# A change to a kernel

A Trainium2 kernel in Tile. Each change is traced through the code before it is run; then its result is given, and at the end why.

## The inputs

From the reference program:

~~~python
D_MODEL = 2048
BATCH = 1
SEQ = 256
DEPTH = 1
D_MIX = D_MODEL
GMLP_WIDTH = D_MIX // 2
GMLP_GROUP = 128
GMLP_HEADS = GMLP_WIDTH // GMLP_GROUP
CHUNK = 128
V_HEAD = 128
MLA_WIDTH = D_MIX - GMLP_WIDTH
MLA_HEADS = MLA_WIDTH // V_HEAD
QK_NOPE = 128
QK_ROPE = 64
Q_RANK = D_MODEL // 4
KV_RANK = D_MODEL // 8
IN_COLS = 2 * GMLP_WIDTH + Q_RANK + KV_RANK + QK_ROPE
D_FF = ((8 * D_MODEL // 3 + 255) // 256) * 256
Q_BLOCK = 128
ROPE_THETA = 10000.0
EPS = 1e-6
N_MOD = 9
kernel_name = "hybrid_gmlp_mla_macaron_adaln_encoder"
_first_inputs = setup_inputs
_narrow_inputs = setup_inputs
~~~

The reference program's inputs, by name, type and shape:

~~~text
x: float32 [1, 256, 2048]
c: float32 [1, 2048]
positions: int32 [1, 256]
w_ada: float32 [1, 2048, 18432]
b_ada: float32 [1, 18432]
ffn1_norm: float32 [1, 2048]
ffn1_w_gate: float32 [1, 2048, 5632]
ffn1_w_up: float32 [1, 2048, 5632]
ffn1_w_down: float32 [1, 5632, 2048]
mix_norm: float32 [1, 2048]
w_in: float32 [1, 2048, 2880]
gmlp_v_norm: float32 [1, 1024]
gmlp_w_s: float32 [1, 8, 128, 128]
gmlp_b_s: float32 [1, 8, 128]
q_lat_norm: float32 [1, 512]
w_uq: float32 [1, 512, 1536]
kv_lat_norm: float32 [1, 256]
w_ukv: float32 [1, 256, 2048]
q_nope_norm: float32 [1, 128]
q_rope_norm: float32 [1, 64]
k_nope_norm: float32 [1, 128]
k_rope_norm: float32 [1, 64]
out_norm_gmlp: float32 [1, 1024]
out_norm_mla: float32 [1, 1024]
w_out: float32 [1, 2048, 2048]
ffn2_norm: float32 [1, 2048]
ffn2_w_gate: float32 [1, 2048, 5632]
ffn2_w_up: float32 [1, 2048, 5632]
ffn2_w_down: float32 [1, 5632, 2048]
final_norm: float32 [1, 2048]
~~~

## The kernel

This version passes the check below.

~~~python
import math
from contextlib import ExitStack
import concourse.bass as bass
import concourse.tile as tile
from concourse import mybir
from concourse._compat import with_exitstack
F32 = mybir.dt.float32
F32R = mybir.dt.float32r
I32 = mybir.dt.int32
AF = mybir.ActivationFunctionType
ALU = mybir.AluOpType
AX = mybir.AxisListType
PSUM = bass.MemoryType.PSUM
P = 128
D = 2048
T = 256
KT = D // P
FF = 5632
NPG = 22
HALF_PG = 11
FK = 22
GROUPS = (3, 3, 3, 3, 4)
PASSES = ((0, 1), (2,), (3,))
EARLY = 4 * len(PASSES[0])
ADA_UP1 = (3,) * 11
ADA_DOWN1 = (1,) * 12 + (0,) * 4
ADA_MIX = {"ckv": (1, 1, 1, 1), "v0": (1, 1, 1, 0), "v1": (1, 1, 0, 1), "u0": (1, 1, 1, 0), "u1": (1, 1, 1, 0),
           "outA": (0, 0, 1, 1, 1, 0, 0, 0), "outM": (0,) * 8}
HEADS = 8
EPS = 1e-6
SCALE = (128 + 64) ** -0.5
SH1, SC1, G1, SH2, SC2, G2, SH3, SC3, G3 = range(9)
COLS = {}
_at = 0
for _name, _n in (
    ("b_ada", 144), ("ffn1_norm", 16), ("mix_norm", 16), ("ffn2_norm", 16), ("final_norm", 16),
    ("q_lat_norm", 4), ("kv_lat_norm", 2), ("q_nope_norm", 1), ("k_nope_norm", 1),
    ("out_norm_gmlp", 8), ("out_norm_mla", 8), ("b_s", 8), ("q_rope_norm", 64), ("k_rope_norm", 64),
    ("inv_freq", 64), ("ident", 128), ("c", 16),
):
    COLS[_name] = (_at, _n)
    _at += _n
NCST = _at
def _parts(value, bits, n):
    out = []
    for _ in range(n - 1):
        e = math.floor(math.log2(value))
        q = 2.0 ** (e - bits + 1)
        part = math.floor(value / q) * q
        out.append(part)
        value -= part
    out.append(value)
    return out
TWO_PI_PARTS = _parts(2.0 * math.pi, 11, 4)
@with_exitstack
def encoder_layer(ctx: ExitStack, tc: tile.TileContext, xT, pos, cst, vnorm, w_ada, gu1k, gu1, dn1,
                  win_a, win_b, wuq, wukv, w_sT, wout, gu2, dn2, outT, *gu1g):
    nc = tc.nc
    dve, act, pe, pool, sync = nc.vector, nc.scalar, nc.tensor, nc.gpsimd, nc.sync
    const = ctx.enter_context(tc.tile_pool(name="const", bufs=1))
    rawp = ctx.enter_context(tc.tile_pool(name="rawp", bufs=5))
    splitp = ctx.enter_context(tc.tile_pool(name="splitp", bufs=4))
    nslot = ctx.enter_context(tc.tile_pool(name="nslot", bufs=1))
    tmp = ctx.enter_context(tc.tile_pool(name="tmp", bufs=2))
    psum = ctx.enter_context(tc.tile_pool(name="psum", bufs=4, space=PSUM))
    h = const.tile([P, KT, T], F32, name="h")
    cs = const.tile([P, NCST], F32, name="cs")
    cb = const.tile([P, D], F32, name="cb")
    mods = const.tile([P, 9, KT], F32, name="mods")
    stats = const.tile([P, 192], F32, name="stats")
    ones_d = const.tile([P, 1], F32, name="ones_d")
    ones_w = const.tile([P, 1], F32, name="ones_w")
    half_m = const.tile([P, 16], F32, name="half_m")
    cosn = const.tile([P, 2, 32], F32, name="cosn")
    sinn = const.tile([P, 2, 32], F32, name="sinn")
    def col(name, a=0, b=None):
        s, n = COLS[name]
        return cs[:, s + a : s + (n if b is None else b)]
    ident = col("ident")
    b_ada = col("b_ada").rearrange("p (m d) -> p m d", m=9)
    sync.dma_start(cs, cst)
    for q in range(4):
        sync.dma_start(h[:, 4 * q : 4 * q + 4], xT[:, 4 * q : 4 * q + 4])
    pool.memset(ones_d, 1.0 / D)
    pool.memset(ones_w, 2.0 / D)
    pool.memset(half_m, -0.5)
    mark = {"stat": 0, "dve": None, "act": None}
    def stat(n):
        at = mark["stat"]
        mark["stat"] = at + n
        return stats[:, at : at + n]
    def bank(tag, name):
        return psum.tile([P, 512], F32, tag=tag, name=name)
    def mm(out, w, x, start, stop):
        return pe.matmul(out, w, x, start=start, stop=stop, skip_group_check=True)
    def mod_col(m, d, pieces=1, pinned=False):
        w = rawp.tile([P, D], F32, tag="raw", name=f"ada{m}_{d}")
        sync.dma_start(w, w_ada[m, d])
        def product():
            acc = mods[:, m, d : d + 1]
            for i in range(pieces):
                sl = slice(i * D // pieces, (i + 1) * D // pieces)
                dve.tensor_tensor_reduce(out=w[:, sl], in0=w[:, sl], in1=cb[:, sl], scale=0.5,
                                         scalar=acc if i else 0.0, op0=ALU.mult, op1=ALU.add, accum_out=acc)
        if pinned:
            with tc.issue_after(mark["dve"].ins):
                product()
        else:
            product()
    def mod_end(m, d0, d1, kind, gain=None):
        v = mods[:, m, d0:d1]
        dve.tensor_tensor(v, v, b_ada[:, m, d0:d1], op=ALU.add)
        if kind == "scale":
            dve.scalar_tensor_tensor(v, v, 1.0, col(gain, d0, d1), op0=ALU.add, op1=ALU.mult)
        elif kind == "gate":
            dve.tensor_scalar(v, v, 0.25, None, op0=ALU.mult)
    plan = []
    for m, kind, gain, d0, d1 in ((SC2, "scale", "mix_norm", 0, KT), (SH2, "shift", None, 0, KT),
                                  (G2, "plain", None, 0, KT), (SC3, "scale", "ffn2_norm", 0, EARLY),
                                  (SH3, "shift", None, 0, EARLY)):
        plan += [(m, d, (m, d0, d1, kind, gain) if d == d1 - 1 else None) for d in range(d0, d1)]
    def ada(n, pieces=1):
        for _ in range(min(n, len(plan))):
            m, d, end = plan.pop(0)
            mod_col(m, d, pieces, True)
            if end:
                mod_end(*end)
    def split(src, n=D, cut=D // 2):
        raw = rawp.tile([P, D], F32, tag="raw", name="raw")
        sync.dma_start(raw[:, :n], src)
        out = []
        for a, b in ((0, cut), (cut, n)):
            hi = splitp.tile([P, D // 2], F32R, tag="hi", name="whi")[:, : b - a]
            lo = splitp.tile([P, D // 2], F32R, tag="lo", name="wlo")[:, : b - a]
            mark["act"] = act.copy(hi, raw[:, a:b])
            mark["dve"] = dve.tensor_tensor(lo, raw[:, a:b], hi.bitcast(F32), op=ALU.subtract)
            out.append((hi, lo))
        return out
    def rstd(ss, n):
        r = stat(n)
        dve.tensor_scalar(ss, ss, EPS, None, op0=ALU.add)
        pool.tensor_tensor(r, ss, half_m[:, :n], op=ALU.pow)
        return r
    class RowNorm:
        def __init__(self, tiles):
            self.acc = tmp.tile([P, T], F32, tag="acc", name="acc")
            self.last = tiles - 1
        def add(self, d, src):
            if d == 0:
                act.activation(self.acc, src, AF.Square)
                return
            sq = tmp.tile([P, T], F32, tag="sq", name="sq")
            act.activation(sq, src, AF.Square)
            if d == self.last:
                self.sq = sq
            else:
                dve.tensor_tensor(self.acc, self.acc, sq, op=ALU.add)
        def done(self, weight):
            ps = bank("aux", "ps_ss")
            for src, first in ((self.acc, True), (self.sq, False)):
                for t in range(2):
                    mm(ps[:, t : t + 1], src[:, t * P : t * P + P], weight, first and t == 0, not first)
            return spread(ps)
    def spread(ps):
        ss = stat(2)
        dve.tensor_scalar(ss, ps[:, 0:2], EPS, None, op0=ALU.add)
        r = stat(2)
        pool.tensor_tensor(r, ss, half_m[:, :2], op=ALU.pow)
        rb = bank("aux", "ps_rb")
        for t in range(2):
            pe.transpose(rb[:, t * P : t * P + P], r[:, t : t + 1].to_broadcast([P, P]), ident)
        return rb[:, :T]
    def new_n():
        return (nslot.tile([P, KT, T], F32R, tag="nh", name="nh"), nslot.tile([P, KT, T], F32R, tag="nl", name="nl"))
    def make_n(n, rb, d, sh, gs):
        nr = tmp.tile([P, T], F32, tag="nr", name="nr")
        s = mods[:, sh, d : d + 1]
        hi, lo = n[0][:, d], n[1][:, d]
        dve.scalar_tensor_tensor(nr, h[:, d], mods[:, gs, d : d + 1], rb, op0=ALU.mult, op1=ALU.mult)
        act.activation(hi, nr, AF.Identity, bias=s)
        dve.scalar_tensor_tensor(lo, nr, s, hi.bitcast(F32), op0=ALU.add, op1=ALU.subtract)
    def acc_of(banks, f):
        return banks[f // 2][:, (f % 2) * T : (f % 2) * T + T]
    def gu_chunk(w, banks, n, kt0, nk, first, last):
        kts = [range(kt0, kt0 + (nk + 1) // 2), range(kt0 + (nk + 1) // 2, kt0 + nk)]
        for (whi, wlo), ks in zip(w, kts):
            hi, lo = (x.rearrange("p (k f c) -> p k f c", k=len(ks), f=4) for x in (whi, wlo))
            for k, kt in enumerate(ks):
                for f in range(4):
                    o = acc_of(banks, f)
                    mm(o, hi[:, k, f], n[0][:, kt], first and kt == kt0 and f % 2 == 0, False)
                    mm(o, hi[:, k, f], n[1][:, kt], False, False)
            for k, kt in enumerate(ks):
                for f in range(4):
                    mm(acc_of(banks, f), lo[:, k, f], n[0][:, kt], False, last and kt == kt0 + nk - 1)
    def swiglu(ftmp, src, slot):
        g, u = src[:, :T], src[:, T:]
        th = ftmp.tile([P, T], F32, tag="th", name="th")
        s = ftmp.tile([P, T], F32, tag="sg", name="sg")
        a = ftmp.tile([P, T], F32, tag="a", name="a")
        act.activation(th, g, AF.Tanh, scale=0.5)
        dve.scalar_tensor_tensor(s, th, 1.0, g, op0=ALU.add, op1=ALU.mult)
        dve.tensor_tensor(a, s, u, op=ALU.mult)
        act.copy(slot[:, 0], a)
        dve.tensor_tensor(slot[:, 1], a, slot[:, 0].bitcast(F32), op=ALU.subtract)
    def ffn(gu, dn, n, gate, ada_pg, ada_dn, lead, groups, prep, norm, before_down=None):
        with tc.tile_pool(name="actp", bufs=1) as actp, tc.tile_pool(name="ftmp", bufs=2) as ftmp:
            def tag(pg):
                return "acc" if pg % 2 == 0 else "aux"
            def finish(pg, banks, slots):
                for j in range(2):
                    f = pg * 2 + j
                    slot = actp.tile([P, 2, T], F32R, tag=f"a{f % FK}", name=f"s{f}")
                    swiglu(ftmp, banks[j], slot)
                    slots.append(slot)
            def keep_part(part, pg, banks):
                for j in range(2):
                    f = pg * 2 + j
                    part[f] = actp.tile([P, 512], F32, tag=f"a{f % FK}", name=f"p{f}")
                    act.copy(part[f], banks[j])
            def take_part(part, pg, banks):
                for j in range(2):
                    act.copy(banks[j], part[pg * 2 + j])
            def in_passes(slots):
                part = {}
                for kgs in PASSES:
                    for pg in range(HALF_PG):
                        banks = [bank(tag(pg), "gu") for _ in range(2)]
                        for kg in kgs:
                            prep(kg, pg)
                            w = split(gu[pg, kg])
                            if kg and kg == kgs[0]:
                                take_part(part, pg, banks)
                            gu_chunk(w, banks, n, kg * 4, 4, kg == 0, kg == 3)
                        if kgs[-1] == 3:
                            finish(pg, banks, slots)
                        else:
                            keep_part(part, pg, banks)
            def grouped(slots):
                part = {}
                banks = [bank(tag(pg), "gu") for pg in range(4) for _ in range(2)]
                for kt in range(GROUPS[0]):
                    scale_n = prep(0, kt)
                    w = split(lead[kt])
                    scale_n()
                    for half in range(2):
                        hi, lo = (x.rearrange("p (f c) -> p f c", f=8) for x in w[half])
                        for f in range(8):
                            o = acc_of(banks, half * 8 + f)
                            mm(o, hi[:, f], n[0][:, kt], kt == 0 and f % 2 == 0, False)
                            mm(o, hi[:, f], n[1][:, kt], False, False)
                        for f in range(8):
                            mm(acc_of(banks, half * 8 + f), lo[:, f], n[0][:, kt], False, kt == GROUPS[0] - 1)
                todo = []
                kt0 = 0
                for kg, nk in enumerate(GROUPS):
                    cuts = [0, nk] if nk <= 4 else [0, (nk + 1) // 2, nk]
                    for pg in range(0 if kg else 4, HALF_PG):
                        todo += [(kg, kt0, pg, a, b) for a, b in zip(cuts, cuts[1:])]
                    kt0 += nk
                def load(kg, kt0, pg, a, b):
                    if a == 0:
                        prep(kg, pg)
                    return split(groups[kg][pg][:, a * 512 : b * 512], (b - a) * 512, (b - a + 1) // 2 * 512)
                w = load(*todo[0])
                for pg in range(4):
                    keep_part(part, pg, banks[2 * pg : 2 * pg + 2])
                for i, (kg, kt0, pg, a, b) in enumerate(todo):
                    if a == 0:
                        banks = [bank(tag(pg), "gu") for _ in range(2)]
                        if kg:
                            take_part(part, pg, banks)
                    gu_chunk(w, banks, n, kt0 + a, b - a, kg == 0 and a == 0, b == GROUPS[kg])
                    if i + 1 < len(todo):
                        w = load(*todo[i + 1])
                    if b == GROUPS[kg]:
                        if kg < len(GROUPS) - 1:
                            keep_part(part, pg, banks)
                        else:
                            finish(pg, banks, slots)
            for half in range(2):
                pgs = range(half * HALF_PG, half * HALF_PG + HALF_PG)
                slots = []
                if half == 0:
                    (grouped if lead is not None else in_passes)(slots)
                else:
                    for i, pg in enumerate(pgs):
                        banks = [bank(tag(pg), "gu") for _ in range(2)]
                        for kg in range(4):
                            w = split(gu[pg - (HALF_PG if lead is not None else 0), kg])
                            if kg < ada_pg[half][i]:
                                ada(1)
                            gu_chunk(w, banks, n, kg * 4, 4, kg == 0, kg == 3)
                        finish(pg, banks, slots)
                for d in range(KT):
                    if half == 0 and before_down:
                        before_down(d)
                    o = bank("acc" if d % 2 else "aux", "dn")[:, :T]
                    for c2 in range(2):
                        w = split(dn[half, d, c2], 11 * P, 6 * P)
                        if c2 < ada_dn[half][d]:
                            ada(1)
                        for part_, k0 in ((0, 0), (1, 6)):
                            hi, lo = (x.rearrange("p (k c) -> p k c", c=P) for x in w[part_])
                            ks = range(6 if part_ == 0 else 5)
                            for k in ks:
                                a = slots[c2 * 11 + k0 + k]
                                mm(o, hi[:, k], a[:, 0], c2 == 0 and part_ == 0 and k == 0, False)
                                mm(o, hi[:, k], a[:, 1], False, False)
                            for k in ks:
                                mm(o, lo[:, k], slots[c2 * 11 + k0 + k][:, 0], False, c2 == 1 and k0 + k == 10)
                    dve.scalar_tensor_tensor(h[:, d], o, mods[:, gate, d : d + 1], h[:, d], op0=ALU.mult, op1=ALU.add)
                    if half == 1:
                        norm.add(d, h[:, d])
    with tc.tile_pool(name="ctmp", bufs=2) as ctmp:
        c = col("c")
        th = ctmp.tile([P, KT], F32, bufs=1, name="thc")
        act.activation(th, c, AF.Tanh, scale=0.5)
        dve.scalar_tensor_tensor(th, th, 1.0, c, op0=ALU.add, op1=ALU.mult)
        for q in range(4):
            ps = bank("acc", "ps_c")
            for k in range(4):
                kt = 4 * q + k
                mm(ps[:, k * P : k * P + P], th[:, kt : kt + 1].to_broadcast([P, P]), ident, True, True)
            act.copy(cb[:, 512 * q : 512 * q + 512], ps)
        acc = ctmp.tile([P, 4, T], F32, bufs=1, name="accx")
        for q in range(4):
            sq = acc if q == 0 else ctmp.tile([P, 4, T], F32, tag="sqx", name="sqx")
            act.activation(sq.rearrange("p a b -> p (a b)"), h[:, 4 * q : 4 * q + 4].rearrange("p a b -> p (a b)"),
                           AF.Square)
            if q:
                dve.tensor_tensor(acc, acc, sq, op=ALU.add)
        dve.tensor_tensor(acc[:, 0:2], acc[:, 0:2], acc[:, 2:4], op=ALU.add)
        ps = bank("aux", "ps_x")
        for t in range(2):
            for k in range(2):
                mm(ps[:, t : t + 1], acc[:, k, t * P : t * P + P], ones_d, k == 0, k == 1)
        rb = spread(ps)
    def rotary_tables(tmp):
        pi = const.tile([P, 2], I32, name="pi")
        pf = stat(2)
        sync.dma_start(pi, pos)
        dve.tensor_copy(pf, pi)
        ang, kk, kh, rc = (tmp[:, 0, 64 * i : 64 * i + 64].rearrange("p (t f) -> p t f", t=2) for i in range(4))
        invf = col("inv_freq").rearrange("p (t f) -> p t f", t=2)
        for t in range(2):
            dve.tensor_scalar(ang[:, t], invf[:, t], pf[:, t : t + 1], None, op0=ALU.mult)
        magic = 1.5 * 2.0 ** 23
        big = magic * 2.0 ** 11
        dve.tensor_scalar(kk, ang, 1.0 / (2.0 * math.pi), magic, op0=ALU.mult, op1=ALU.add)
        dve.tensor_scalar(kk, kk, magic, None, op0=ALU.subtract)
        dve.tensor_scalar(kh, kk, big, None, op0=ALU.add)
        dve.tensor_scalar(kh, kh, big, None, op0=ALU.subtract)
        dve.tensor_tensor(kk, kk, kh, op=ALU.subtract)
        for p in TWO_PI_PARTS:
            dve.scalar_tensor_tensor(ang, kh, -p, ang, op0=ALU.mult, op1=ALU.add)
            dve.scalar_tensor_tensor(ang, kk, -p, ang, op0=ALU.mult, op1=ALU.add)
        lim = 3.1415925
        dve.tensor_scalar(rc, ang, math.pi / 2, None, op0=ALU.add)
        dve.tensor_scalar(kk, rc, math.pi, -2.0 * math.pi, op0=ALU.is_gt, op1=ALU.mult)
        dve.tensor_tensor(rc, rc, kk, op=ALU.add)
        dve.tensor_scalar(ang, ang, lim, -lim, op0=ALU.min, op1=ALU.max)
        dve.tensor_scalar(rc, rc, lim, -lim, op0=ALU.min, op1=ALU.max)
        with tc.issue_after(mark["act"].ins):
            act.activation(sinn, ang, AF.Sin)
            act.activation(cosn, rc, AF.Sin)
    n1 = new_n()
    rb1 = tmp.tile([P, T], F32, tag="sq", name="rb1")
    act.copy(rb1, rb)
    def scale_shift(d):
        mod_end(SC1, d, d + 1, "scale", "ffn1_norm")
        mod_end(SH1, d, d + 1, "shift")
        make_n(n1, rb1, d, SH1, SC1)
    ahead = {}
    at = 0
    for kg, nk in enumerate(GROUPS[:-1]):
        at += nk
        pgs = range(4 if kg == 0 else 0, HALF_PG)
        jobs = [(m, d) for d in range(at, at + GROUPS[kg + 1]) for m in (SC1, SH1)]
        for i, pg in enumerate(pgs):
            ahead[kg, pg] = jobs[i * len(jobs) // len(pgs) : (i + 1) * len(jobs) // len(pgs)]
    lead_in = [True]
    def prep1(kg, pg):
        if lead_in[0]:
            mod_col(SC1, pg)
            mod_col(SH1, pg)
            lead_in[0] = pg < GROUPS[0] - 1
            return lambda: scale_shift(pg)
        for m, d in ahead.get((kg, pg), ()):
            mod_col(m, d)
            if m == SH1:
                scale_shift(d)
    def gate_col(m):
        def load(d):
            mod_col(m, d, 1, True)
            mod_end(m, d, d + 1, "gate")
        return load
    none = [0] * KT
    norm = RowNorm(KT)
    ffn(gu1, dn1, n1, G1, (none, ADA_UP1), (none, ADA_DOWN1), gu1k, gu1g, prep1, norm, gate_col(G1))
    rb2 = norm.done(ones_d)
    n2 = new_n()
    with tc.tile_pool(name="mix", bufs=1) as mix, tc.tile_pool(name="mtmp", bufs=1) as mtmp:
        u = mix.tile([P, 2, 1024], F32, name="u")
        vg = mix.tile([P, 2, 1024], F32, name="vg")
        cqT = mix.tile([P, 2, 4, T], F32R, tag="cm", name="cqT")
        ckvT = mix.tile([P, 2, 2, T], F32R, name="ckvT")
        kpeT = mix.tile([P, T], F32, name="kpeT")
        kT = mix.tile([P, 8, T], F32, name="kT")
        vat = mix.tile([P, 2, 1024], F32, name="vat")
        def pair(tag, name, n=512):
            return [bank(tag, name)[:, :n] for _ in range(2)]
        def a_form(w, banks, lhs, kts, first, last):
            per = len(kts) // 2
            for half in range(2):
                hi, lo = (x.rearrange("p (k c) -> p k c", k=per) for x in w[half])
                ks = kts[half * per : half * per + per]
                for i, kt in enumerate(ks):
                    for t in range(2):
                        tok = slice(t * P, t * P + P)
                        mm(banks[t], lhs[0][:, kt, tok], hi[:, i], first and half == 0 and i == 0, False)
                        mm(banks[t], lhs[1][:, kt, tok], hi[:, i], False, False)
                for i, kt in enumerate(ks):
                    for t in range(2):
                        mark["pe"] = mm(banks[t], lhs[0][:, kt, t * P : t * P + P], lo[:, i], False,
                                        last and half == 1 and i == per - 1)
        def proj(i, kg, banks, n_ada, prep=False):
            if prep:
                for d in range(kg * 4, kg * 4 + 4):
                    make_n(n2, rb2, d, SH2, SC2)
            w = split(win_a[i, kg])
            ada(n_ada)
            a_form(w, banks, n2, list(range(kg * 4, kg * 4 + 4)), kg == 0, kg == 3)
        def sumsq(src, acc, n, scratch):
            act.activation(scratch, src, AF.Square, scale=1.0 / math.sqrt(n), accum_out=acc)
        def transpose_split(src, kts, dst, gain):
            for k0 in range(0, kts, 2):
                ps = bank("aux", "tp")
                for k in range(k0, k0 + 2):
                    for t in range(2):
                        o = (k - k0) * T + t * P
                        pe.transpose(ps[:, o : o + P], src[:, t, k * P : k * P + P], ident)
                for k in range(k0, k0 + 2):
                    s = ps[:, (k - k0) * T : (k - k0) * T + T]
                    g = col(gain, k, k + 1)
                    act.activation(dst[0][:, k], s, AF.Identity, scale=g)
                    dve.scalar_tensor_tensor(dst[1][:, k], s, g, dst[0][:, k].bitcast(F32), op0=ALU.mult,
                                             op1=ALU.subtract)
        def rotate(dst, x, heads):
            shp = [P, 2, heads, 32]
            ca, sa = cosn.unsqueeze(2).to_broadcast(shp), sinn.unsqueeze(2).to_broadcast(shp)
            x1, x2 = x[:, :, :, :32], x[:, :, :, 32:]
            p1, p2, p3, p4 = (mtmp.tile(shp, F32, tag=f"p{i}", name=f"p{i}") for i in range(4))
            dve.tensor_tensor(p1, x1, ca, op=ALU.mult)
            dve.tensor_tensor(p2, x2, sa, op=ALU.mult)
            dve.tensor_tensor(p3, x1, sa, op=ALU.mult)
            dve.tensor_tensor(p4, x2, ca, op=ALU.mult)
            dve.tensor_tensor(dst[:, :, :, :32], p1, p2, op=ALU.subtract)
            dve.tensor_tensor(dst[:, :, :, 32:], p3, p4, op=ALU.add)
        banks = pair("acc", "cq")
        for kg in range(4):
            proj(0, kg, banks, 0, True)
        rotary_tables(mix.tile([P, 2, 512], F32, tag="g", bufs=2, name="angles"))
        cq = mix.tile([P, 2, 512], F32, tag="g", bufs=2, name="cq")
        ss = stat(2)
        for t in range(2):
            sumsq(banks[t], ss[:, t : t + 1], 512, cq[:, t])
        r = rstd(ss, 2)
        for t in range(2):
            act.activation(cq[:, t], banks[t], AF.Identity, scale=r[:, t : t + 1])
        banks = pair("acc", "ckv", 320)
        for kg in range(4):
            w = split(win_b[kg], 1280, 640)
            ada(ADA_MIX["ckv"][kg])
            a_form(w, banks, n2, list(range(kg * 4, kg * 4 + 4)), kg == 0, kg == 3)
        transpose_split(cq, 4, (cqT[:, 0], cqT[:, 1]), "q_lat_norm")
        ckv = mix.tile([P, 2, 512], F32, tag="g", bufs=2, name="ckv")
        kpd = ckv[:, :, 384:512].rearrange("p t (a b) -> p t a b", a=2)
        ss = stat(4)
        for t in range(2):
            sumsq(banks[t][:, :256], ss[:, t : t + 1], 256, ckv[:, t, :256])
            sumsq(banks[t][:, 256:], ss[:, 2 + t : 3 + t], 64, ckv[:, t, 256:320])
        r = rstd(ss, 4)
        for t in range(2):
            act.activation(ckv[:, t, :256], banks[t][:, :256], AF.Identity, scale=r[:, t : t + 1])
            dve.scalar_tensor_tensor(ckv[:, t, 256:320], banks[t][:, 256:], r[:, 2 + t : 3 + t], col("k_rope_norm"),
                                     op0=ALU.mult, op1=ALU.mult)
        rotate(kpd[:, :, 0:1], ckv[:, :, 256:320].unsqueeze(2), 1)
        dve.tensor_copy(kpd[:, :, 1], kpd[:, :, 0])
        vn = mix.tile([P, 1024], F32, tag="pp", bufs=2, name="vn")
        wsT = mix.tile([P, 8, P], F32, tag="pp", bufs=2, name="wsT")
        ssv = stat(4)
        def gelu_v(i, banks):
            for t in range(2):
                v = vg[:, t, i * 512 : i * 512 + 512]
                act.activation(v, banks[t], AF.Gelu_apprx_tanh)
                sumsq(v, ssv[:, 2 * i + t : 2 * i + t + 1], 1024, u[:, t, i * 512 : i * 512 + 512])
        def gelu_u(i, banks):
            for t in range(2):
                act.activation(u[:, t, i * 512 : i * 512 + 512], banks[t], AF.Gelu_apprx_tanh)
        banks = pair("acc", "v0")
        for kg in range(4):
            proj(1, kg, banks, ADA_MIX["v0"][kg])
            if kg == 1:
                ps = bank("aux", "tpk")
                for t in range(2):
                    pe.transpose(ps[:, t * P : t * P + P], kpd[:, t].rearrange("p a b -> p (a b)"), ident)
                act.copy(kpeT, ps[:, :T])
                transpose_split(ckv, 2, (ckvT[:, 0], ckvT[:, 1]), "kv_lat_norm")
        gelu_v(0, banks)
        sync.dma_start(vn, vnorm)
        sync.dma_start(wsT, w_sT)
        def kv_proj(w, g, name):
            banks = pair("aux", name)
            cols = slice(g * 512, g * 512 + 512)
            for i in range(2):
                for t in range(2):
                    tok = slice(t * P, t * P + P)
                    mm(banks[t], ckvT[:, 0, i, tok], w[i][0][:, cols], i == 0, False)
                    mm(banks[t], ckvT[:, 1, i, tok], w[i][0][:, cols], False, False)
            for i in range(2):
                for t in range(2):
                    mm(banks[t], ckvT[:, 0, i, t * P : t * P + P], w[i][1][:, cols], False, i == 1)
            return banks
        def k_group(w, g):
            banks = kv_proj(w, g, "kproj")
            kn = mix.tile([P, 2, 512], F32, tag="g", bufs=2, name="kn")
            ss = stat(8)
            for t in range(2):
                for hd in range(4):
                    sl = slice(hd * P, hd * P + P)
                    sumsq(banks[t][:, sl], ss[:, t * 4 + hd : t * 4 + hd + 1], 128, kn[:, t, sl])
            r = rstd(ss, 8)
            for t in range(2):
                dve.tensor_tensor(kn[:, t].rearrange("p (a b) -> p a b", a=4),
                                  banks[t].rearrange("p (a b) -> p a b", a=4),
                                  r[:, t * 4 : t * 4 + 4].unsqueeze(2).to_broadcast([P, 4, P]), op=ALU.mult)
            return kn
        def k_flip(kn, g):
            for h0 in range(0, 4, 2):
                ps = bank("aux", "tpkn")
                for hd in range(2):
                    for t in range(2):
                        o = hd * T + t * P
                        pe.transpose(ps[:, o : o + P], kn[:, t, (h0 + hd) * P : (h0 + hd) * P + P], ident)
                act.activation(kT[:, g * 4 + h0 : g * 4 + h0 + 2].rearrange("p a b -> p (a b)"), ps, AF.Identity,
                               scale=col("k_nope_norm"))
        def v_group(w, g):
            banks = kv_proj(w, g, "vproj")
            for t in range(2):
                act.copy(vat[:, t, g * 512 : g * 512 + 512], banks[t])
        def q_group(g, tag="aux"):
            banks = pair(tag, "qproj", 384)
            w = split(wuq[g], 1536, 768)
            a_form(w, banks, (cqT[:, 0], cqT[:, 1]), [0, 1, 2, 3], True, True)
            qn = mix.tile([P, 2, 512], F32, tag="g", bufs=2, name="qn")
            ss = stat(8)
            for t in range(2):
                for j in range(2):
                    for sl, n, i in ((slice(j * P, j * P + P), 128, j), (slice(256 + j * 64, 320 + j * 64), 64, 2 + j)):
                        sumsq(banks[t][:, sl], ss[:, t * 4 + i : t * 4 + i + 1], n, qn[:, t, sl])
            r = rstd(ss, 8)
            for t in range(2):
                for j in range(2):
                    act.activation(qn[:, t, j * P : j * P + P], banks[t][:, j * P : j * P + P], AF.Identity,
                                   scale=r[:, t * 4 + j : t * 4 + j + 1])
                    dve.scalar_tensor_tensor(qn[:, t, 256 + j * 64 : 320 + j * 64],
                                             banks[t][:, 256 + j * 64 : 320 + j * 64],
                                             r[:, t * 4 + 2 + j : t * 4 + 3 + j], col("q_rope_norm"),
                                             op0=ALU.mult, op1=ALU.mult)
            rotate(qn[:, :, 384:512].rearrange("p t (a b) -> p t a b", a=2),
                   qn[:, :, 256:384].rearrange("p t (a b) -> p t a b", a=2), 2)
            return qn
        def q_flip(qn):
            ps = bank("aux", "tpq")
            for j in range(2):
                for t in range(2):
                    o = j * T + t * P
                    pe.transpose(ps[:, o : o + P], qn[:, t, j * P : j * P + P], ident)
            qT = mix.tile([P, 2, T], F32, tag="qT", bufs=2, name="qT")
            act.activation(qT.rearrange("p a b -> p (a b)"), ps, AF.Identity, scale=col("q_nope_norm"))
            ps = bank("aux", "tpr")
            for t in range(2):
                pe.transpose(ps[:, t * P : t * P + P], qn[:, t, 384:512], ident)
            qrT = mix.tile([P, T], F32, tag="qrT", bufs=2, name="qrT")
            act.copy(qrT, ps[:, :T])
            return qT, qrT
        banks = pair("acc", "v1")
        proj(2, 0, banks, ADA_MIX["v1"][0])
        proj(2, 1, banks, ADA_MIX["v1"][1])
        w = split(wukv[0])
        kn0 = k_group(w, 0)
        proj(2, 2, banks, ADA_MIX["v1"][2])
        k_flip(kn0, 0)
        kn1 = k_group(w, 1)
        proj(2, 3, banks, ADA_MIX["v1"][3])
        gelu_v(1, banks)
        k_flip(kn1, 1)
        w = split(wukv[1])
        v_group(w, 0)
        dve.tensor_tensor(ssv[:, 0:2], ssv[:, 0:2], ssv[:, 2:4], op=ALU.add)
        r = rstd(ssv[:, 0:2], 2)
        for t in range(2):
            dve.scalar_tensor_tensor(vg[:, t], vg[:, t], r[:, t : t + 1], vn, op0=ALU.mult, op1=ALU.mult)
        v_group(w, 1)
        banks = pair("acc", "u0")
        for kg in range(4):
            proj(3, kg, banks, ADA_MIX["u0"][kg])
            if kg == 0:
                qs = [q_group(0)]
        gelu_u(0, banks)
        ssA = stat(4)
        def gate(i):
            for t in range(2):
                sl = slice(i * 512, i * 512 + 512)
                dve.tensor_tensor(u[:, t, sl], u[:, t, sl], vg[:, t, sl], op=ALU.mult)
                sumsq(u[:, t, sl], ssA[:, 2 * i + t : 2 * i + t + 1], 1024, vg[:, t, sl])
        def rstd2(ss):
            dve.tensor_tensor(ss[:, 0:2], ss[:, 0:2], ss[:, 2:4], op=ALU.add)
            return rstd(ss[:, 0:2], 2)
        for hg in range(2):
            for t in range(2):
                ps = bank("aux", "spat")
                for j in range(4):
                    hd = hg * 4 + j
                    mm(ps[:, j * P : j * P + P], wsT[:, hd], vg[:, t, hd * P : hd * P + P], True, True)
                for j in range(4):
                    hd = hg * 4 + j
                    act.activation(vg[:, t, hd * P : hd * P + P], ps[:, j * P : j * P + P], AF.Identity,
                                   bias=col("b_s", hd, hd + 1))
        gate(0)
        banks = pair("acc", "u1")
        qT = []
        for kg in range(4):
            proj(4, kg, banks, ADA_MIX["u1"][kg])
            if kg == 0:
                qT.append(q_flip(qs[0]))
                qs.append(q_group(1))
            if kg == 2:
                qT.append(q_flip(qs[1]))
        gelu_u(1, banks)
        mA = None
        def a_rows():
            rA = rstd2(ssA)
            for i in range(2):
                for t in range(2):
                    sl = slice(i * 512, i * 512 + 512)
                    dve.tensor_scalar(u[:, t, sl], u[:, t, sl], rA[:, t : t + 1], None, op0=ALU.mult)
        def a_flip():
            mA = nslot.tile([P, KT, T], F32R, tag="nl", name="mA")
            transpose_split(u, 8, (mA[:, :8], mA[:, 8:]), "out_norm_gmlp")
            return mA
        mT = mix.tile([P, 8, T], F32, tag="cm", name="mT")
        norm_m = RowNorm(8)
        def scores(g, j):
            rows = slice(64 * j, 64 * j + 64)
            qt, qrt = qT[g]
            sc = bank("aux", "sc")
            for t in range(2):
                o = sc[:, t * T : t * T + T]
                mm(o, qt[:, j, t * P : t * P + P], kT[:, g * 2 + j], True, False)
                mm(o, qrt[rows, t * P : t * P + P], kpeT[rows], False, True)
            mx, sm, rs = stat(2), stat(2), stat(2)
            dve.tensor_reduce(mx, sc.rearrange("p (a b) -> p a b", a=2), axis=AX.X, op=ALU.max)
            dve.tensor_scalar(mx, mx, -SCALE, None, op0=ALU.mult)
            pp = mix.tile([P, 2, 2, T], F32, tag="pp", bufs=2, name="pp")
            for t in range(2):
                act.activation(pp[:, 0, t], sc[:, t * T : t * T + T], AF.Exp, bias=mx[:, t : t + 1], scale=SCALE,
                               accum_out=sm[:, t : t + 1])
            dve.reciprocal(rs, sm)
            for t in range(2):
                dve.tensor_scalar(pp[:, 0, t], pp[:, 0, t], rs[:, t : t + 1], None, op0=ALU.mult)
            return pp
        def values(hd, pp, after):
            ps = bank("aux", "tpp")
            with tc.issue_after(after.ins):
                for kh in range(2):
                    for t in range(2):
                        o = kh * T + t * P
                        pe.transpose(ps[:, o : o + P], pp[:, 0, t, kh * P : kh * P + P], ident)
            act.copy(pp[:, 1].rearrange("p a b -> p (a b)"), ps)
            av = bank("aux", "av")[:, :T]
            for kh in range(2):
                mm(av, vat[:, kh, hd * P : hd * P + P], pp[:, 1, kh], kh == 0, kh == 1)
            act.copy(mT[:, hd], av)
            norm_m.add(hd, mT[:, hd])
        def out_pair(part, dp, m, after=None):
            w = split(wout[part, dp])
            ada(ADA_MIX["outM" if part else "outA"][dp], 2)
            for e in range(2):
                d = dp * 2 + e
                hi, lo = (x.rearrange("p (k c) -> p k c", k=8) for x in w[e])
                o = bank("acc", "wo")[:, :T]
                for k in range(8):
                    mm(o, hi[:, k], m[:, k], k == 0, False)
                    mm(o, hi[:, k], m[:, 8 + k], False, False)
                for k in range(8):
                    mark["pe"] = mm(o, lo[:, k], m[:, k], False, k == 7)
                dve.scalar_tensor_tensor(h[:, d], o, mods[:, G2, d : d + 1], h[:, d], op0=ALU.mult, op1=ALU.add)
                if after:
                    after(d, h[:, d])
        gate(1)
        a_rows()
        pps = {}
        pps[0] = scores(0, 0)
        qs.append(q_group(2, "acc"))
        mA = a_flip()
        pps[1] = scores(0, 1)
        values(0, pps[0], mark["pe"])
        qs.append(q_group(3, "acc"))
        qT.append(q_flip(qs[2]))
        pps[2] = scores(1, 0)
        values(1, pps[1], mark["pe"])
        qT.append(q_flip(qs[3]))
        out_pair(0, 0, mA)
        pps[3] = scores(1, 1)
        values(2, pps[2], mark["pe"])
        out_pair(0, 1, mA)
        pps[4] = scores(2, 0)
        values(3, pps[3], mark["pe"])
        out_pair(0, 2, mA)
        pps[5] = scores(2, 1)
        values(4, pps[4], mark["pe"])
        out_pair(0, 3, mA)
        pps[6] = scores(3, 0)
        values(5, pps[5], mark["pe"])
        out_pair(0, 4, mA)
        pps[7] = scores(3, 1)
        values(6, pps[6], mark["pe"])
        out_pair(0, 5, mA)
        values(7, pps[7], mark["pe"])
        rbm = norm_m.done(ones_w)
        mM = nslot.tile([P, KT, T], F32R, tag="nh", name="mM")
        for k in range(8):
            hr = tmp.tile([P, T], F32, tag="nr", name="hr")
            g = col("out_norm_mla", k, k + 1)
            dve.tensor_tensor(hr, rbm, mT[:, k], op=ALU.mult)
            act.activation(mM[:, k], hr, AF.Identity, scale=g)
            dve.scalar_tensor_tensor(mM[:, 8 + k], hr, g, mM[:, k].bitcast(F32), op0=ALU.mult, op1=ALU.subtract)
        out_pair(0, 6, mA)
        out_pair(0, 7, mA)
        norm = RowNorm(KT)
        for dp in range(8):
            out_pair(1, dp, mM, norm.add)
        ada(len(plan))
    rb3 = norm.done(ones_d)
    n3 = new_n()
    rb3s = tmp.tile([P, T], F32, tag="acc", name="rb3s")
    ahead3 = {}
    cut = EARLY // 4
    chunks = [(kg, pg) for kgs in PASSES[:-1] for pg in range(HALF_PG) for kg in kgs][cut:]
    jobs = [(m, d) for d in range(EARLY, KT) for m in (SC3, SH3)]
    for i, at in enumerate(chunks):
        ahead3[at] = jobs[i * len(jobs) // len(chunks) : (i + 1) * len(jobs) // len(chunks)]
    def prep3(kg, pg):
        if pg == 0 and kg < cut:
            for d in range(kg * 4, kg * 4 + 4):
                make_n(n3, rb3, d, SH3, SC3)
            if kg == 0:
                act.copy(rb3s, rb3)
        for m, d in ahead3.get((kg, pg), ()):
            mod_col(m, d, 1, True)
            if m == SH3:
                mod_end(SC3, d, d + 1, "scale", "ffn2_norm")
                mod_end(SH3, d, d + 1, "shift")
                make_n(n3, rb3s, d, SH3, SC3)
    norm = RowNorm(KT)
    ffn(gu2, dn2, n3, G3, (none, none), (none, none), None, None, prep3, norm, gate_col(G3))
    rb = norm.done(ones_d)
    with tc.tile_pool(name="fin", bufs=1) as fin:
        o = fin.tile([P, KT, T], F32, name="o")
        rbs = fin.tile([P, T], F32, name="rbs")
        for d in range(KT):
            act.activation(h[:, d], h[:, d], AF.Identity, scale=col("final_norm", d, d + 1))
        for eng, a, b in ((dve, 0, 2), (pool, 12, 13), (dve, 2, 4), (pool, 13, 14), (dve, 4, 7), (pool, 14, 15), (dve, 7, 10), (pool, 15, 16), (dve, 10, 12)):
            if a == 12:
                act.copy(rbs, rb)
            r = rb if eng is dve else rbs
            eng.tensor_tensor(o[:, a:b], h[:, a:b], r.unsqueeze(1).to_broadcast([P, b - a, T]), op=ALU.mult)
            sync.dma_start(outT[:, a:b], o[:, a:b])
def _layout(inputs):
    import numpy as np
    a = {k: np.asarray(v) for k, v in inputs.items()}
    keep = np.ascontiguousarray
    def columns(v, n):
        return v.reshape(n, P).T
    def rows(v):
        return np.broadcast_to(v.reshape(1, -1), (P, v.size))
    def gate_up(g, u):
        w = np.stack([g.reshape(4, 4, P, NPG, 2, P), u.reshape(4, 4, P, NPG, 2, P)], axis=5)
        return keep(w.transpose(3, 0, 2, 1, 4, 5, 6).reshape(NPG, 4, P, D))
    def down(w):
        return keep(w.reshape(2, 2, 11, P, KT, P).transpose(0, 4, 1, 3, 2, 5).reshape(2, KT, 2, P, 11 * P))
    inv_freq = (10000.0 ** (-np.arange(0, 64, 2, dtype=np.float32) / np.float32(64))).astype(np.float32)
    cst = np.concatenate([
        columns(a["b_ada"], 144), columns(a["ffn1_norm"], 16), columns(a["mix_norm"], 16), columns(a["ffn2_norm"], 16),
        columns(a["final_norm"], 16), columns(a["q_lat_norm"], 4), columns(a["kv_lat_norm"], 2),
        columns(a["q_nope_norm"], 1), columns(a["k_nope_norm"], 1), columns(a["out_norm_gmlp"], 8),
        columns(a["out_norm_mla"], 8), a["gmlp_b_s"][0].T, rows(a["q_rope_norm"]), rows(a["k_rope_norm"]),
        rows(np.concatenate([inv_freq, inv_freq])), np.eye(P, dtype=np.float32),
        columns(a["c"], 16),
    ], axis=1)
    w_in = a["w_in"][0]
    parts = [w_in[:, 2048:2560], w_in[:, 1024:1536], w_in[:, 1536:2048], w_in[:, 0:512], w_in[:, 512:1024]]
    win_a = np.stack([p.reshape(4, 4, P, 512).transpose(0, 2, 1, 3).reshape(4, P, D) for p in parts])
    win_b = w_in[:, 2560:].reshape(4, 4, P, 320).transpose(0, 2, 1, 3).reshape(4, P, 1280)
    uq = a["w_uq"][0].reshape(4, P, 4, 2, 192)
    uq = np.concatenate([uq[..., :128].reshape(4, P, 4, 256), uq[..., 128:].reshape(4, P, 4, 128)], axis=-1)
    uq = uq.transpose(2, 1, 0, 3).reshape(4, P, 1536)
    ukv = a["w_ukv"][0].reshape(2, P, 8, 2, P).transpose(3, 1, 0, 2, 4).reshape(2, P, D)
    wout = a["w_out"][0].reshape(2, 8, P, 8, 2, P).transpose(0, 3, 2, 4, 1, 5).reshape(2, 8, P, D)
    gu1 = gate_up(a["ffn1_w_gate"][0], a["ffn1_w_up"][0])
    k_major = gu1[:HALF_PG].reshape(HALF_PG, 4, P, 4, 512).transpose(1, 3, 0, 2, 4).reshape(KT, HALF_PG, P, 512)
    gu1k = keep(k_major[: GROUPS[0], :4].transpose(0, 2, 1, 3).reshape(GROUPS[0], P, D))
    starts = np.cumsum((0,) + GROUPS)
    gu1g = {
        f"gu1_{g}": keep(k_major[starts[g] : starts[g + 1]].transpose(1, 2, 0, 3).reshape(HALF_PG, P, GROUPS[g] * 512))
        for g in range(len(GROUPS))
    }
    return {
        "xT": keep(a["x"][0].T.reshape(KT, P, T).transpose(1, 0, 2)),
        "pos": keep(a["positions"].reshape(2, P).T),
        "cst": keep(cst),
        "vnorm": keep(rows(a["gmlp_v_norm"])),
        "w_ada": keep(a["w_ada"][0].reshape(D, 9, KT, P).transpose(1, 2, 3, 0)),
        "gu1k": gu1k,
        "gu1": keep(gu1[HALF_PG:]),
        "dn1": down(a["ffn1_w_down"][0]),
        "win_a": keep(win_a),
        "win_b": keep(win_b),
        "wuq": keep(uq),
        "wukv": keep(ukv),
        "w_sT": keep(a["gmlp_w_s"][0].transpose(2, 0, 1)),
        "wout": keep(wout),
        "gu2": gate_up(a["ffn2_w_gate"][0], a["ffn2_w_up"][0]),
        "dn2": down(a["ffn2_w_down"][0]),
        **gu1g,
    }
def kernel(**inputs):
    import numpy as _np
    import concourse.bacc as _bacc
    import concourse.tile as _tile
    from concourse import mybir as _mybir
    from concourse.bass_utils import run_bass_kernel_spmd as _run
    nc = _bacc.Bacc("TRN2", target_bir_lowering=False, num_devices=1)
    arrays, args = {}, []
    for name, a in _layout(inputs).items():
        arrays[f"in_{name}_dram"] = a
        args.append(nc.dram_tensor(f"in_{name}_dram", a.shape, _mybir.dt.from_np(a.dtype), kind="ExternalInput").ap())
    out = nc.dram_tensor("out_0_dram", (P, KT, T), F32, kind="ExternalOutput").ap()
    with _tile.TileContext(nc) as tc:
        encoder_layer(tc, *args[:16], out, *args[16:])
    r = _run(nc, [arrays], core_ids=[0])
    got = r.results[0]["out_0_dram"]
    return _np.ascontiguousarray(got.transpose(1, 0, 2).reshape(D, T).T.reshape(1, T, D))
~~~

## The check

Each version is built for the chip and then run in the instruction-level simulator with its race detector on. The run must end, and the outputs must be finite and agree with the reference within bounds. A version can fail by a data race, a semaphore race, a deadlock, NaN or inf, wrong values, a read of memory that it has not written, or a refusal by the build. The simulator fills memory that was never written with NaN and refuses most reads of bytes that still belong to an earlier tile. Tile gives a tile its slot at its first write; tiles of one tag take their slots in the order in which the code first writes them, while other ready work may be reordered; a deadlock over slots is found when the kernel is built. The race detector takes semaphore waits and drains, with what follows from them, as order. Queue order serves between TensorE's matmuls and transposes, except in the row-tile case below; on another engine it does not order a compute instruction's write after an earlier compute instruction's read, whatever the distance. It also counts as data races, when nothing orders them, two engines on one PSUM bank and 32-partition quadrant, reads included; two matmuls from different row tiles of one tiling mode into one bank and quadrant; and two Pool instructions in which different Q7 cores both read or both write the same 16 partitions, the cores being counted from each operand's start partition. A wait on an engine's compute instruction covers its earlier compute instructions. Most reads of SBUF or PSUM bytes last written under another tensor's name are refused, padding included.

## Change 1, to the kernel above

~~~diff
--- before.py
+++ after.py
@@ -33,14 +33,16 @@
 COLS = {}
 _at = 0
 for _name, _n in (
-    ("b_ada", 144), ("ffn1_norm", 16), ("mix_norm", 16), ("ffn2_norm", 16), ("final_norm", 16),
+    ("ident", 128), ("c", 16), ("b_ada", 144), ("ffn1_norm", 16),
+    ("mix_norm", 16), ("ffn2_norm", 16), ("final_norm", 16),
     ("q_lat_norm", 4), ("kv_lat_norm", 2), ("q_nope_norm", 1), ("k_nope_norm", 1),
     ("out_norm_gmlp", 8), ("out_norm_mla", 8), ("b_s", 8), ("q_rope_norm", 64), ("k_rope_norm", 64),
-    ("inv_freq", 64), ("ident", 128), ("c", 16),
+    ("inv_freq", 64),
 ):
     COLS[_name] = (_at, _n)
     _at += _n
 NCST = _at
+NCST1 = COLS["mix_norm"][0]
 def _parts(value, bits, n):
     out = []
     for _ in range(n - 1):
@@ -64,7 +66,8 @@
     tmp = ctx.enter_context(tc.tile_pool(name="tmp", bufs=2))
     psum = ctx.enter_context(tc.tile_pool(name="psum", bufs=4, space=PSUM))
     h = const.tile([P, KT, T], F32, name="h")
-    cs = const.tile([P, NCST], F32, name="cs")
+    cs1 = const.tile([P, NCST1], F32, name="cs1")
+    cs2 = const.tile([P, NCST - NCST1], F32, name="cs2")
     cb = const.tile([P, D], F32, name="cb")
     mods = const.tile([P, 9, KT], F32, name="mods")
     stats = const.tile([P, 192], F32, name="stats")
@@ -75,10 +78,11 @@
     sinn = const.tile([P, 2, 32], F32, name="sinn")
     def col(name, a=0, b=None):
         s, n = COLS[name]
+        cs, s = (cs1, s) if s < NCST1 else (cs2, s - NCST1)
         return cs[:, s + a : s + (n if b is None else b)]
     ident = col("ident")
     b_ada = col("b_ada").rearrange("p (m d) -> p m d", m=9)
-    sync.dma_start(cs, cst)
+    sync.dma_start(cs1, cst[:, :NCST1])
     for q in range(4):
         sync.dma_start(h[:, 4 * q : 4 * q + 4], xT[:, 4 * q : 4 * q + 4])
     pool.memset(ones_d, 1.0 / D)
@@ -125,7 +129,7 @@
             mod_col(m, d, pieces, True)
             if end:
                 mod_end(*end)
-    def split(src, n=D, cut=D // 2):
+    def split(src, n=D, cut=D // 2, second=None):
         raw = rawp.tile([P, D], F32, tag="raw", name="raw")
         sync.dma_start(raw[:, :n], src)
         out = []
@@ -133,7 +137,10 @@
             hi = splitp.tile([P, D // 2], F32R, tag="hi", name="whi")[:, : b - a]
             lo = splitp.tile([P, D // 2], F32R, tag="lo", name="wlo")[:, : b - a]
             mark["act"] = act.copy(hi, raw[:, a:b])
-            mark["dve"] = dve.tensor_tensor(lo, raw[:, a:b], hi.bitcast(F32), op=ALU.subtract)
+            if a and second is not None:
+                second.tensor_tensor(lo, raw[:, a:b], hi.bitcast(F32), op=ALU.subtract)
+            else:
+                mark["dve"] = dve.tensor_tensor(lo, raw[:, a:b], hi.bitcast(F32), op=ALU.subtract)
             out.append((hi, lo))
         return out
     def rstd(ss, n):
@@ -155,20 +162,31 @@
                 self.sq = sq
             else:
                 dve.tensor_tensor(self.acc, self.acc, sq, op=ALU.add)
-        def done(self, weight):
+        def done(self, weight, warm=False):
             ps = bank("aux", "ps_ss")
             for src, first in ((self.acc, True), (self.sq, False)):
                 for t in range(2):
-                    mm(ps[:, t : t + 1], src[:, t * P : t * P + P], weight, first and t == 0, not first)
-            return spread(ps)
-    def spread(ps):
+                    last = mm(ps[:, t : t + 1], src[:, t * P : t * P + P], weight, first and t == 0, not first)
+                if warm and first:
+                    keep_warm(last, 3)
+            return spread(ps, last if warm else None)
+    def keep_warm(after, n):
+        idle = bank("aux", "idle")
+        with tc.issue_after(after.ins):
+            for _ in range(n):
+                mm(idle[:, :P], ident, cb[:, :P], True, True)
+    def spread(ps, warm=None):
+        if warm is not None:
+            keep_warm(warm, 3)
         ss = stat(2)
         dve.tensor_scalar(ss, ps[:, 0:2], EPS, None, op0=ALU.add)
         r = stat(2)
         pool.tensor_tensor(r, ss, half_m[:, :2], op=ALU.pow)
         rb = bank("aux", "ps_rb")
         for t in range(2):
-            pe.transpose(rb[:, t * P : t * P + P], r[:, t : t + 1].to_broadcast([P, P]), ident)
+            last = pe.transpose(rb[:, t * P : t * P + P], r[:, t : t + 1].to_broadcast([P, P]), ident)
+        if warm is not None:
+            keep_warm(last, 4)
         return rb[:, :T]
     def new_n():
         return (nslot.tile([P, KT, T], F32R, tag="nh", name="nh"), nslot.tile([P, KT, T], F32R, tag="nl", name="nl"))
@@ -241,7 +259,7 @@
                 banks = [bank(tag(pg), "gu") for pg in range(4) for _ in range(2)]
                 for kt in range(GROUPS[0]):
                     scale_n = prep(0, kt)
-                    w = split(lead[kt])
+                    w = split(lead[kt], second=pool)
                     scale_n()
                     for half in range(2):
                         hi, lo = (x.rearrange("p (f c) -> p f c", f=8) for x in w[half])
@@ -386,6 +404,8 @@
             mod_col(SH1, pg)
             lead_in[0] = pg < GROUPS[0] - 1
             return lambda: scale_shift(pg)
+        if kg == 1 and pg == 0:
+            sync.dma_start(cs2, cst[:, NCST1:])
         for m, d in ahead.get((kg, pg), ()):
             mod_col(m, d)
             if m == SH1:
@@ -398,7 +418,7 @@
     none = [0] * KT
     norm = RowNorm(KT)
     ffn(gu1, dn1, n1, G1, (none, ADA_UP1), (none, ADA_DOWN1), gu1k, gu1g, prep1, norm, gate_col(G1))
-    rb2 = norm.done(ones_d)
+    rb2 = norm.done(ones_d, True)
     n2 = new_n()
     with tc.tile_pool(name="mix", bufs=1) as mix, tc.tile_pool(name="mtmp", bufs=1) as mtmp:
         u = mix.tile([P, 2, 1024], F32, name="u")
@@ -743,7 +763,7 @@
         for dp in range(8):
             out_pair(1, dp, mM, norm.add)
         ada(len(plan))
-    rb3 = norm.done(ones_d)
+    rb3 = norm.done(ones_d, True)
     n3 = new_n()
     rb3s = tmp.tile([P, T], F32, tag="acc", name="rb3s")
     ahead3 = {}
@@ -793,12 +813,12 @@
         return keep(w.reshape(2, 2, 11, P, KT, P).transpose(0, 4, 1, 3, 2, 5).reshape(2, KT, 2, P, 11 * P))
     inv_freq = (10000.0 ** (-np.arange(0, 64, 2, dtype=np.float32) / np.float32(64))).astype(np.float32)
     cst = np.concatenate([
-        columns(a["b_ada"], 144), columns(a["ffn1_norm"], 16), columns(a["mix_norm"], 16), columns(a["ffn2_norm"], 16),
-        columns(a["final_norm"], 16), columns(a["q_lat_norm"], 4), columns(a["kv_lat_norm"], 2),
+        np.eye(P, dtype=np.float32), columns(a["c"], 16), columns(a["b_ada"], 144), columns(a["ffn1_norm"], 16),
+        columns(a["mix_norm"], 16), columns(a["ffn2_norm"], 16), columns(a["final_norm"], 16),
+        columns(a["q_lat_norm"], 4), columns(a["kv_lat_norm"], 2),
         columns(a["q_nope_norm"], 1), columns(a["k_nope_norm"], 1), columns(a["out_norm_gmlp"], 8),
         columns(a["out_norm_mla"], 8), a["gmlp_b_s"][0].T, rows(a["q_rope_norm"]), rows(a["k_rope_norm"]),
-        rows(np.concatenate([inv_freq, inv_freq])), np.eye(P, dtype=np.float32),
-        columns(a["c"], 16),
+        rows(np.concatenate([inv_freq, inv_freq])),
     ], axis=1)
     w_in = a["w_in"][0]
     parts = [w_in[:, 2048:2560], w_in[:, 1024:1536], w_in[:, 1536:2048], w_in[:, 0:512], w_in[:, 512:1024]]
~~~

### Trace

1. The hunks, in order.
 - `COLS` is reordered so that `ident`, `c`, `b_ada` and `ffn1_norm` come first; `NCST1` is the offset of `mix_norm`.
 - Tile `cs` becomes `cs1` and `cs2`; `col` picks one of them. The first load moves only `cst[:, :NCST1]`.
 - `split` takes `second`, an engine for the second half's `lo` subtraction.
 - `RowNorm.done` and `spread` take `warm`. The new `keep_warm` allocates a PSUM tile of tag `aux` and issues matmuls into columns 0:128.
 - `grouped` passes `second=pool` for the lead weights.
 - `prep1` loads `cs2` at kg 1, pg 0.
 - `rb2` and `rb3` are made with `warm=True`.
 - `_layout` reorders the `cst` columns.

2. Column offsets. `ident` 0, `c` 128, `b_ada` 144, `ffn1_norm` 288, `mix_norm` 304, so `NCST1` is 304. `ffn2_norm` is 320, `final_norm` 336, `q_lat_norm` 352, `kv_lat_norm` 356, the two nope norms 358 and 359, the out norms 360 and 368, `b_s` 376, the rope norms 384 and 448, `inv_freq` 512, and the end is 576. The new `np.concatenate` lists eye, c, b_ada, ffn1, mix, ffn2, final, q_lat, kv_lat, nope norms, out norms, b_s, rope rows, inv_freq: the same order and widths. `cs2` has 272 columns, and `s - NCST1` gives 0 for `mix_norm` and 208 to 272 for `inv_freq`. No entry straddles 304. Bytes are 1216 + 1088 = 2304, the old size, both multiples of 32. Values match.

3. Does anything read `cs2` before its load is written in the code? The start uses `ident`, `c`, `b_ada` and `ffn1_norm`, all below 304. `scale_shift` uses only `ffn1_norm` and `b_ada`. `prep1` runs for kt 0, 1, 2 in the lead; at pg = 2, `lead_in[0] = pg < GROUPS[0] - 1` becomes False. Then `todo` runs kg 0, pg 4 to 10, followed by (1, 3, 0, 0, 3). `load` has a == 0 and calls `prep(1, 0)`, so the DMA is emitted, once. The first `mix_norm` read is `mod_end(*end)` for SC2, inside `ada`, which is first called in half 1. That is later in the code, so Tile sees a read after write. Rotary, gains and `final_norm` come later still. No other line names `cs`: closed.

4. The Pool subtraction. The operands are `raw[:, 1024:2048]` F32, `hi.bitcast(F32)` and `lo` F32R, all in SBUF, so Pool's lack of PSUM access does not matter. `a` is 0 for the first half, which stays on DVE and still sets `mark["dve"]`; the pinned `ada` calls have a live anchor. Pool starts at partition 0 with 128 partitions in every use, so each Q7 core touches its own 16 partitions and the core rule is not broken. The `raw` slot is released after ACT, DVE and Pool have read it, since a release depends on all accessors. The `lo` slot was last read by PE, and its new writer waits on that release. The subtraction itself is unchanged. The Trainium skill's GPSIMD page makes it slower than VectorE here, not different in value.

5. `keep_warm` operands. `ident` is in `cs1`; `cb[:, :P]` was fully written at the start and lives in a bufs=1 constant pool. The output is 128 fp32 columns in one bank. Nothing reads it, so NaN cannot travel from it. `after.ins` on a matmul result has precedent in `mark["pe"]`; on a transpose result it is new, and no printed line shows what `pe.transpose` returns. That remains a small build risk.

6. Slots of `aux`, 4 banks. The first-write order in `done(ones_d, True)` is `ps_ss`, idle, idle, `ps_rb`, idle. Could the fifth tile block? Each idle tile is released once its matmuls end, with no reader. `ps_ss` is freed by the DVE add. Only `ps_rb` stays. The first idle follows `last` of the `acc` loop, and `ps_ss` already holds its slot then; the `sq` matmuls need no new slot. The second idle follows those matmuls, and the third follows the transposes. Every edge points backwards, so no cycle exists.

7. Accumulation inside `ps_ss`. Idle matmuls with start=True fall between the two source passes. PSUM rule 2 of the Trainium skill says such a matmul clears bits over its own bank only, and idle is a different live tile and thus a different bank. The partial sums survive. The `ps_rb` bank is likewise separate from the third idle.

8. Later users of those banks. An idle matmul clears the bits of a whole bank and sets only columns 0:128. Does any later tile rely on set bits? `take_part` does: ACT writes a bank, then `gu_chunk` runs with first False. After `rb2` come the mix projections, all opening with start=True. After `rb3` comes `in_passes`, whose pass 0 has kg == 0: f = 0 clears the bank with start and f = 1 to 3 fill all 512 columns. Odd pg 1, 3, 5, 7, 9 write ten `aux` tiles before pass 1 calls `take_part`.

9. Are all four banks covered by those ten? The slot-picking order is not printed. Partial bits are not new in these banks: `av` wrote only 256 columns after a start, `ps_ss` only two columns, and `wo` 256 in the `acc` banks. The old code therefore already entered pass 0 with partly clear banks. What the change alters is which slots are free and in what order when pass 0 begins: the idle tiles move the rotation. With rotation, ten tiles reach every bank; `rb3` gives its slot back after pg 0's `make_n` and `act.copy(rb3s, rb3)`. A policy that leaves a bank untouched for all of pass 0 and takes it in a later pass would be needed for a fault, and the tile demand is the same in all three passes.

10. PSUM engine conflicts. Idle banks pass from PE to ACT or DVE users only through a release wait that Tile emits, so two engines do not meet on one bank. Between the idle matmuls' own writes, queue order serves, with one row tile of 128.

11. Weighing. No certain fault appears. The riskiest new access is the idle start=True matmul in `aux` banks that `take_part` later fills; pass 0's `kg == 0` start over all 512 columns closes it under rotation. The unprinted return of `pe.transpose` and F32R output on Pool are the lesser doubts. The forecast is a pass.

Verdict before the run: it passes the check (chance of passing: 80 in 100).

### Result

The version passed the check.

## Why change 1 passed

A near version read memory that it had not written, or went out of bounds:

~~~text
RuntimeError: Attempt to read data for sbuf tensor cs2_75 (id: 8) accessed memory that's uninitialized
~~~

From that version to this one:

~~~diff
--- before.py
+++ after.py
@@ -405,4 +405,6 @@
             lead_in[0] = pg < GROUPS[0] - 1
             return lambda: scale_shift(pg)
+        if kg == 1 and pg == 0:
+            sync.dma_start(cs2, cst[:, NCST1:])
         for m, d in ahead.get((kg, pg), ()):
             mod_col(m, d)
@@ -417,5 +419,4 @@
     norm = RowNorm(KT)
     ffn(gu1, dn1, n1, G1, (none, ADA_UP1), (none, ADA_DOWN1), gu1k, gu1g, prep1, norm, gate_col(G1))
-    sync.dma_start(cs2, cst[:, NCST1:])
     rb2 = norm.done(ones_d, True)
     n2 = new_n()
~~~

The easiest place to break it was the new tile `cs2`, which holds every column from `mix_norm` on. Its load must come before its first reader in the order the code writes them.

The first reader is inside the first `ffn` call. In half 1, `ADA_UP1 = (3,) * 11` makes three `ada(1)` calls per `pg`. The 16th call, in the sixth `pg`, completes SC2 and runs `mod_end(*end)`, whose `col(gain, d0, d1)` with `mix_norm` reads `cs2`. The passing version loads it in `prep1` under `if kg == 1 and pg == 0`. That is reached in half 0 through `load`, once, so Tile sees a read after a write.

The near version placed `sync.dma_start(cs2, cst[:, NCST1:])` after the whole `ffn` call. The `mix_norm` read then preceded any write, and the run said that `cs2_75` "accessed memory that's uninitialized". The message names the tensor, not the reader; this `mod_end` is the likely one.

The deciding rule comes from the code and the message: Tile orders accesses as traced, so a load traced after its reader cannot supply it.

On a chip. No chip run of this version is shown, and a pass in the simulator leaves that open.

The trace in hindsight. The forecast was right. Step 3 decided it: it traced the load to `prep(1, 0)` and the first `mix_norm` read to `ada` in half 1, the very pair that the near version inverts.

Step 8 is false where it says "f = 0 clears the bank with start and f = 1 to 3 fill all 512 columns". `acc_of` uses `banks[f // 2]`, so f 0 and 1 fill one bank; f 2, which also starts, and f 3 fill the other.

Step 9 rests on a guess about slot rotation. The pass does not show the slot order, only that no wrong values came of it in this run; it does settle the doubts about the return of `pe.transpose` and F32R output on Pool.

To carry over. When a constant tile is split and part of its load is deferred, find the first traced reader of the deferred part, including calls hidden in helpers run inside an earlier phase, and check that the load is traced before it.
